# A change to a kernel

A Trainium2 kernel in raw Bass. Each change is traced through the code before it is run; then its result is given, and at the end why.

## The inputs

From the reference program:

~~~python
D_MODEL = 1024
BATCH = 1
SEQ = 1024
DEPTH = 1
D_MIX = 2 * D_MODEL
D_POOL = D_MIX // 2
D_MLSTM = D_MIX - D_POOL
POOL_WINDOWS = (2, 4, 8, 16)
N_POOL_GROUPS = len(POOL_WINDOWS)
POOL_GROUP_DIM = D_POOL // N_POOL_GROUPS
N_HEADS = 4
HEAD_DIM = D_MLSTM // N_HEADS
QKV_BLOCK = 4
N_QKV_BLOCKS = D_MLSTM // QKV_BLOCK
CONV_WIDTH = 5
CHUNK = 128
N_DIRS = 2
EPS = 1e-6
NEG_INF = -1e30
D_MIX_2 = D_MODEL
HEAD_DIM_2 = 64
W_A = D_MIX_2 // 4
W_B = D_MIX_2 // 4
W_C = D_MIX_2 - W_A - W_B
N_HEADS_A = W_A // HEAD_DIM_2
N_Q_HEADS = W_C // HEAD_DIM_2
GQA_GROUP = 4
N_KV_HEADS = N_Q_HEADS // GQA_GROUP
KV_W = N_KV_HEADS * HEAD_DIM_2
CONV_WIDTH_2 = 31
CONV_PAD = CONV_WIDTH_2 // 2
WINDOW = 128
BLOCK = 128
N_BUCKETS = 32
MAX_DISTANCE = 128
LN_EPS = 1e-5
NEG_INF_2 = -1e30
DEEPNORM_ALPHA = (2 * DEPTH) ** 0.25
DEEPNORM_BETA = (8 * DEPTH) ** -0.25
SPLITS = (W_A, W_A, W_A,
          W_B, W_B, W_B,
          W_C, KV_W, KV_W, W_C)
_drawn_inputs = setup_inputs
def setup_inputs(seed=0):
    out = dict(first_inputs(seed))
    for name, value in second_inputs(seed + 1).items():
        if name != "x":
            out[name + "_2"] = value
    return out
def setup_inputs(seed=0):
    import zlib
    import numpy as np
    out = dict(_drawn_inputs(seed))
    spreads = {}
    factors = {'conv_b': 3.953,
     'ln_in_b_2': 2.77,
     'gmlp_ln_g_2': 8.0,
     'gmlp_ln_b_2': 53.043,
     'b_spatial_2': 6.273,
     'conv_b_2': 8.0,
     'conv_ln_g_2': 8.0,
     'conv_ln_b_2': 39.963,
     'attn_sink_2': 64.0,
     'rel_bias_2': 5.475,
     'post_ln_b_2': 2.737}
    for name, (base, spread) in spreads.items():
        noise = np.random.default_rng([zlib.crc32(name.encode()), seed]).standard_normal(out[name].shape)
        drawn = base * np.exp(spread * noise) if base else spread * noise
        out[name] = __import__('jax').numpy.asarray(drawn.astype(out[name].dtype))
    for name, factor in factors.items():
        out[name] = (out[name] * factor).astype(out[name].dtype)
    return out
~~~

## The kernel

This version passes the check below. Parts that the changes do not touch are left out, as marked.

~~~python
from contextlib import ExitStack
import numpy as np
import concourse.bass as bass
from concourse import mybir
F32 = mybir.dt.float32
F32R = mybir.dt.float32r
ALU = mybir.AluOpType
ACT = mybir.ActivationFunctionType
AX_X = mybir.AxisListType.X
P = 128
S = 1024
D = 1024
NT = S // P
KT = D // P
HALF = 512
CW = 256
# ... lines 17 to 20 left out
PAD = 16
XPAD = S + 2 * PAD
# ... lines 23 to 30 left out
GPAD = S + 2 * PAD2
# ... lines 32 to 47 left out
def shape_constants():
# ... lines 49 to 54 left out
    for g, w in enumerate(WINDOWS):
        left = (w - 1) // 2
        right = w - 1 - left
        t = np.concatenate([np.arange(8), np.arange(S - 8, S)])
        count = np.minimum(t + right, S - 1) - np.maximum(t - left, 0) + 1
# ... lines 60 to 82 left out
def build(nc, I, out):
# ... lines 84 to 116 left out
    sources = {
        "w_in": I["w_in"][0], "w_out_pool": I["w_out"][0][0:D, :], "w_out_m": I["w_out"][0][D:2 * D, :],
        "w_in_2": I["w_in_2"][0], "w_out_2": I["w_out_2"][0],
    }
    x_v = I["x"][0].rearrange("(t p) d -> p t d", p=P)
    out_v = out[0].rearrange("(t p) d -> p t d", p=P)
    hpool_d = nc.dram_tensor("hpool", [P, NT, D], F32).ap()
    smz_d = nc.dram_tensor("smz", [P, KT, S], F32).ap()
# ... lines 125 to 130 left out
    with ctx:
# ... lines 132 to 142 left out
        wraw = sb("wraw", [P, KT, CW])
        whi = [sb(f"whi{i}", [P, KT, CW], F32R) for i in range(2)]
        wlo = [sb(f"wlo{i}", [P, KT, CW], F32R) for i in range(2)]
        SL = KT * S
        (u_hi, u_lo, qT0, qT1, kt0, kt1, v0, v1, ST0, ST1, Wb, yt1, tmpj, smzb, h2, Q, y2a, _q, y2b, glu, _h, agb) = region(
            2 * SL,
            [("u_hi", [P, KT, S], F32R), ("u_lo", [P, KT, S], F32R)],
            [("qT0", [P, 2, S], F32), ("qT1", [P, 2, S], F32),
             ("kt0", [P, NT, HD], F32), ("kt1", [P, NT, HD], F32),
             ("v0", [P, NT, AUG], F32), ("v1", [P, NT, AUG], F32),
             ("ST0", [P, NT, P], F32), ("ST1", [P, NT, P], F32), ("Wb", [P, 2, P], F32),
             ("yt1", [P, HALF], F32), ("tmpj", [P, 2, AUG], F32),
             ("smzb", [P, HALF], F32)],
            [("h2", [P, NT, D], F32), ("Q", [P, 4, NT * CW], F32)],
            [("y2a", [P, 4, 2, S], F32R), ("_q", [P, 2, NT * CW], F32), ("y2b", [P, 2, 2, S], F32R)],
            [("glu", [P, 2, GPAD], F32), ("_h", [P, 6 * S - 2 * GPAD - 4], F32), ("agb", [P, 2, S], F32)],
        )
        xr, yp_hi, um, ym_hi, x2_hi, res = region(
            SL, [("xr", [P, NT, D], F32)], [("yp_hi", [P, KT, S], F32R)], [("um", [P, KT, S], F32)],
            [("ym_hi", [P, KT, S], F32R)], [("x2_hi", [P, KT, S], F32R)], [("res", [P, NT, D], F32)])
        yp_lo, cc, ym_lo, x2_lo, y2c = region(
# ... lines 164 to 169 stand in the diff
        cacc = gated[2]
        def y2(j, part):
            if j < 4:
# ... lines 173 to 179 stand in the diff
         rif, rl, rb, r4, rz, rp, rpc, rms8, rn,
         _y, gob, lgb, lbb, sqj,
         kA, kB, vt, qT2, rbias, sp, pT,
         _a, wsr, wsT, sg, bb, bsb,
         pog, pob) = region(
            8976,
# ... lines 186 to 192 stand in the diff
            [("hc0", [P, NT, HD], F32), ("Pm", [P, 2, P], F32), ("kwb", [P, 2, HD], F32), ("bdh", [P, 2, P], F32),
             ("Amat", [P, KT, P], F32), ("hc1", [P, NT, HD], F32), ("Cst", [P, 2, 2, AUG], F32),
             ("tmpi", [P, 2, AUG], F32), ("yt0", [P, HALF], F32),
             ("gs", [P, 2, 2, NH, NT], F32), ("nM", [ROWS, P], F32), ("cols", [P, 5, ROWS], F32)],
            [("rif", [ROWS, 2, P], F32), ("rl", [ROWS, P], F32), ("rb", [ROWS, P], F32),
             ("r4", [ROWS, 4, P], F32), ("rz", [ROWS, P], F32), ("rp", [ROWS, 2], F32),
             ("rpc", [ROWS, 4], F32), ("rms8", [36, 4, NT], F32), ("rn", [ROWS, ROWS], F32)],
            [("_y", [P, 4, HALF], F32), ("gob", [P, D], F32), ("lgb", [P, D], F32), ("lbb", [P, D], F32),
             ("sqj", [P, HALF], F32)],
            [("kA", [P, S], F32), ("kB", [P, S], F32), ("vt", [P, NT, P], F32), ("qT2", [P, 2, S], F32),
             ("rbias", [P, 4, BAND], F32), ("sp", [P, 2, 2, SPW], F32), ("pT", [P, 2, BAND], F32)],
            [("_a", [P, 5 * S], F32), ("wsr", [P, 4, P], F32), ("wsT", [P, 4, P], F32), ("sg", [P, 2, HALF], F32),
             ("bb", [P, 2, P], F32), ("bsb", [P, 2, P], F32)],
            [("pog", [P, D], F32), ("pob", [P, D], F32)],
        )
        hcs, tmps = (hc0, hc1), (tmpi, tmpj)
        gsum = cva[:, 0, :]
        yts = (yt0, yt1)
# ... lines 211 to 219 left out
        ones = sb("ones", [P, P])
        eps = sb("eps", [P, 1])
        ss = sb("ss", [P, NT])
        v1_ = sb("v1_", [P, NT])
        sd = sb("sd", [P, NT])
        rs = sb("rs", [P, NT])
        bn = sb("bn", [P, NT, 2, 6])
        mv = sb("mv", [P, NT, 2])
        den = sb("den", [P, 2, 2])
        sink = sb("sink", [P, 8])
        nsink = sb("nsink", [P, 8])
        nm = sb("nm", [P, 2, 2])
        v2_ = sb("v2_", [P, NT])
        ssb = sb("ssb", [P, NT])
        nmr = sb("nmr", [P, NT])
        smx = sb("smx", [P, 2, 2])
        rcx = sb("rcx", [P, 2, 2])
        bank = [ctx.enter_context(nc.psum_tensor(f"bank{i}", [P, 512], F32)) for i in range(4)]
# ... lines 238 to 244 stand in the diff
            "t_vec t_x t_gemm t_mix t_bt t_gate t_rows t_hw t_st t_upd t_inter "
            "t_intra t_h t_x2 t_sp t_cv t_vt t_sc t_pt t_pv "
# ... lines 247 to 253 stand in the diff
        ).split()
        s = {n: sem(n) for n in names}
        l_x = [sem(f"l_x{i}") for i in range(NT)]
        block = ctx.enter_context(nc.Block())
        def unit(n):
            h, p, d = n // 16, n % 16 // 2, n % 2
            ck = p if d == 0 else NT - 1 - p
            return h, p, d, ck, d * 32 + h * 8 + ck
        def upd_of(h, p, d):
            return h * 14 + p * 2 + d
        FILL = {m: (m,) for m in range(12)}
        TURN = {7: 0, 9: 1, 11: 2, 13: 3}
        GATE_MUL = {16 * h + m + 2: 4 * (h - 1) + i for h in range(1, NH) for m, i in TURN.items()}
        GATE_LOW = {16 * h + m + 3: 4 * (h - 1) + i for h in range(1, NH) for m, i in TURN.items()}
        def feature_tile(w, i):
            return (i % 2, i // 2) if w in (W_POOL, W_BA, W_BB, W_Q1) else (i // 2, i % 2)
        def head_quarter(n):
            return (2 * (n // 4) + n % 2, n % 4 // 2) if n >= 12 else (n // 2, n % 2)
# ... lines 272 to 292 left out
        def _(sp_):
            def wt(w):
# ... lines 295 to 297 left out
                if layout == "o":
                    k = c // 2 * HALF
                    sp_.dma_start(wraw[:, :, :].rearrange("p (k b) n -> p k (b n)", b=2), sources[name][k:k + HALF, :].rearrange("(k p) n -> p k n", p=P)
                                  [:, :, c % 2 * HALF:(c % 2 + 1) * HALF]).then_inc(s["l_wraw"], 16)
                    return
                sp_.dma_start(wraw[:, :, :], sources[name].rearrange("(k p) n -> p k n", p=P)
                              [:, :, c * CW:(c + 1) * CW]).then_inc(s["l_wraw"], 16)
            sp_.dma_start(xr[:, 0, :], x_v[:, 0, :]).then_inc(l_x[0], 16)
            sp_.dma_start(cst[:, :], I["cst"]).then_inc(s["l_cst"], 16)
# ... lines 307 to 312 left out
            for n, (name, i) in enumerate(rows):
                sp_.dma_start(vrow[8 * n + 8:8 * n + 16, :], I[name][i].rearrange("(j p) -> j p", p=P)
                              ).then_inc(s["l_rows"], 16)
            sp_.dma_start(vrow[V_CW:V_CW2, :], I["conv_w"][0].rearrange("k (j p) -> (k j) p", p=P)
                          ).then_inc(s["l_rows"], 16)
            o = V_CW2
            sp_.dma_start(vrow2[0:62, :], I["conv_w_2"][0].rearrange("k (j p) -> (k j) p", p=P)
                          ).then_inc(s["l_rows"], 16)
            sp_.dma_start(vrow2[V_CB2 - o:V_CB2 - o + 2, :], I["conv_b_2"][0].rearrange("(j p) -> j p", p=P)
                          ).then_inc(s["l_rows"], 16)
            for name, at in (("gmlp_ln_g_2", V_GG), ("gmlp_ln_b_2", V_GB), ("conv_ln_g_2", V_LG),
                             ("conv_ln_b_2", V_LB)):
                sp_.dma_start(vrow2[at - o:at - o + 2, :], I[name][0].rearrange("(j p) -> j p", p=P)
                              ).then_inc(s["l_rows"], 16)
            sp_.dma_start(msk[:, :, :], I["masks"]).then_inc(s["l_mask"], 16)
            sp_.dma_start(hot[:, :], I["hot"]).then_inc(s["l_hot"], 16)
            sp_.wait_ge(s["g_init"], 1)
            sp_.dma_start(relw[0:32, :], I["rel_bias_2"]).then_inc(s["l_hot"], 16)
            for n, name in enumerate(("w_q", "w_k", "w_v")):
                sp_.dma_start(wn[:, n, :, :], I[name][0].rearrange("(j b) i o -> (b i) j o", b=32)
                              ).then_inc(s["l_wn"], 16)
            sp_.dma_start(gbias[:, :, :], I["b_gates"][0].partition_broadcast(P)).then_inc(s["l_gb"], 16)
            sp_.dma_start(sink[:, :], I["attn_sink_2"][0].partition_broadcast(P)).then_inc(s["l_gb"], 16)
            wt(1)
# ... lines 337 to 346 stand in the diff
                    sp_.wait_ge(s["o_rel"], 16)
                    sp_.dma_start(rel_d, bass.AP(row_t, 0, [[RELS, 8], [0, P], [1, RELS]])).then_inc(s["o_band"], 16)
            sp_.wait_ge(s["v_ylo"], 16)
            sp_.wait_ge(s["t_mix"], 16)
            def rows_h(q):
                return slice(4 * q, 4 * q + 4)
            def cols_h(half):
                return slice(half * HALF, (half + 1) * HALF)
            def load_h(half, q):
                sp_.dma_start(hst[:, rows_h(q), :], x_v[:, rows_h(q), cols_h(half)]).then_inc(s[f"l_xh{q}"], 16)
            def store_h(half, q):
                sp_.wait_ge(s["v_hp"], 16 * half + 8 + 4 * q + 4)
                sp_.dma_start(hpool_d[:, rows_h(q), cols_h(half)], hst[:, rows_h(q), :]).then_inc(s[f"o_h{q}"], 16)
            for q in range(2):
                load_h(0, q)
            wt(W_OP + 2)
            for q in range(2):
                store_h(0, q)
# ... lines 365 to 372 left out
            for d in range(2):
                sp_.dma_start(wg[:, :, d, :], I["w_gates"][0, d].rearrange("(c p) g -> p c g", p=P)
                              ).then_inc(s["l_wg"], 16)
            for w in range(W_OP + 6, W_MZ + 2):
                wt(w)
            for n in range(16):
                sp_.wait_ge(s["a_mz"], n + 1)
# ... lines 380 to 408 left out
            for n in range(12):
                if n == 0:
                    sp_.wait_ge(s["t_gate"], 1)
                    sp_.wait_ge(s["a_c"], KT)
# ... lines 413 to 422 left out
            sp_.wait_ge(s["a_W"], NU)
# ... lines 424 to 428 left out
            sp_.dma_start(gob[:, :], I["norm_out_g"].partition_broadcast(P)).then_inc(s["l_ln"], 16)
            sp_.dma_start(lgb[:, :], I["ln_in_g_2"].partition_broadcast(P)).then_inc(s["l_ln"], 16)
            sp_.wait_ge(s["t_h"], 16)
            sp_.dma_start(lbb[:, :], I["ln_in_b_2"].partition_broadcast(P)).then_inc(s["l_ln"], 16)
# ... lines 433 to 441 left out
            sp_.dma_start(wsr[:, :, :], I["w_spatial_2"][0].rearrange("h i j -> i h j")).then_inc(s["l_rows2"], 16)
            for h in range(4):
                sp_.dma_start(bsb[64 * (h % 2):64 * (h % 2) + 64, h // 2, :],
                              I["b_spatial_2"][0, h].partition_broadcast(64)).then_inc(s["l_rows2"], 16)
# ... lines 446 to 475 left out
            sp_.dma_start(pog[:, :], I["post_ln_g_2"].partition_broadcast(P)).then_inc(s["l_po"], 16)
            sp_.dma_start(pob[:, :], I["post_ln_b_2"].partition_broadcast(P)).then_inc(s["l_po"], 16)
# ... lines 478 to 489 left out
        def _(g_):
            def split(w):
                g_.wait_ge(s["l_wraw"], 16 * (w + 1))
# ... lines 493 to 497 left out
                g_.tensor_tensor(wlo[w % 2][:, :, :], wraw[:, :, :], whi[w % 2][:, :, :].bitcast(F32),
                                 ALU.subtract).then_inc(s["w_lo"], 1)
# ... lines 500 to 502 left out
            g_.memset(px[:, :, 0:PAD], 0.0).then_inc(s["g_init"], 1)
            g_.memset(px[:, :, PAD + S:XPAD], 0.0).then_inc(s["g_init"], 1)
            g_.wait_ge(s["v_xn"], 4)
            g_.wait_ge(s["w_hi"], 1)
            for part in range(4):
                ks = slice(2 * part, 2 * part + 2)
                g_.tensor_tensor(wlo[0][:, ks, :], wraw[:, ks, :], whi[0][:, ks, :].bitcast(F32), ALU.subtract
# ... lines 510 to 513 left out
            g_.wait_ge(s["l_wn"], 48)
            g_.wait_ge(s["l_cst"], 16)
# ... lines 516 to 553 left out
            def gate_low(n):
                j, nh = head_quarter(n)
                sl = slice(nh * HALF, (nh + 1) * HALF)
                y = yts[n % 2][:, :] if n < 12 else yt_last(n - 12)
                g_.wait_ge(s["a_ymhi"], n + 1)
                g_.tensor_tensor(ym_lo[:, j, sl], y, ym_hi[:, j, sl].bitcast(F32), ALU.subtract
                                 ).then_inc(s["g_ymlo"], 1)
            def units(h):
                g_.wait_ge(s["a_hq"], 12 * h + 8)
                g_.wait_ge(s["v_cols"], 1)
                for n in range(16 * h, 16 * h + 16):
                    _, _, _, ck, _ = unit(n)
                    if n % 16 == 0:
                        g_.wait_ge(s["a_st"], 2 * (h + 1))
                    g_.wait_ge(s["a_W"], n + 1)
# ... lines 569 to 584 left out
            g_.wait_ge(s["l_mask"], 16)
# ... lines 586 to 594 left out
            def gain(t, half):
                g_.wait_ge(s["l_ln"], 48)
                g_.wait_ge(s["a_ss2"], NT * half + t + 1)
                sl = slice(half * HALF, (half + 1) * HALF)
# ... lines 599 to 609 left out
            g_.memset(glu[:, :, PAD2 + S:GPAD], 0.0).then_inc(s["g_init"], 1)
            g_.wait_ge(s["l_gb"], 32)
# ... lines 612 to 615 left out
            def split_part(w, part):
                if part == 0:
                    g_.wait_ge(s["l_wraw"], 16 * (w + 1))
                    g_.wait_ge(s["t_gemm"], done(w - 2))
                ks = slice(2 * part, 2 * part + 2)
# ... lines 621 to 623 left out
                ins = g_.tensor_tensor(wlo[w % 2][:, ks, :], wraw[:, ks, :], whi[w % 2][:, ks, :].bitcast(F32),
                                       ALU.subtract)
# ... lines 626 to 660 left out
        def _(pe):
# ... lines 662 to 677 left out
            def three(ps, pairs_hi_lo, k, nk):
                (ah, al), (bh, bl) = pairs_hi_lo
                pe.matmul(ps, al, bh, start=(k == 0), stop=False)
                pe.matmul(ps, ah, bl, start=False, stop=False)
                return pe.matmul(ps, ah, bh, start=False, stop=(k == nk - 1))
            def group(w, i, hi, lo, name, value, ks=range(KT), ps=None, whole=True, part=0, parts=1):
# ... lines 684 to 694 left out
                for k in ks:
                    if k >= nk:
                        break
                    if layout == "f":
                        mt, nh = feature_tile(w, i)
                        c, t = slice(mt * P, (mt + 1) * P), slice(nh * HALF, (nh + 1) * HALF)
                        mm = three(ps[:, :], ((wh[:, k, c], wl[:, k, c]), (hi[:, k, t], lo[:, k, t])), k, KT)
                    elif layout == "o":
                        j, t = plan[w][1] // 2 * 4 + k, slice(i * P, (i + 1) * P)
                        mm = three(ps[:, :], ((hi(j)[:, t], lo(j)[:, t]), (wh[:, k, :], wl[:, k, :])),
                                   part * nk + k, parts * nk)
                    else:
                        c, t = slice(0, CW), slice(i * P, (i + 1) * P)
                        mm = three(ps[:, 0:CW],
# ... lines 709 to 712 left out
            pe.wait_ge(s["l_cst"], 16)
            pe.wait_ge(s["l_g"], 16)
# ... lines 715 to 732 left out
            ps = ring_g("a_px", 1)
            for k in range(KT):
# ... lines 735 to 739 left out
                group(0, 0, u_hi, u_lo, "a_px", 1, ks=range(k, k + 1), ps=ps, whole=False)
            group(0, 1, u_hi, u_lo, "a_px", 2)
# ... lines 742 to 744 left out
            ps = ring_g("a_px", 3)
            for k in range(KT):
                pe.wait_ge(s["v_ulo"], KT + k + 1)
                group(0, 2, u_hi, u_lo, "a_px", 3, ks=range(k, k + 1), ps=ps)
                if k + 3 < KT:
                    turn_x(k + 3)
            for g in range(4):
                for i in range(0 if g else 3, 4):
                    group(2 * g, i, u_hi, u_lo, "a_px", 4 * g + i + 1)
                if g == 0:
                    pe.wait_ge(s["l_rows"], 16 * 11)
                    ps = ring_x("v_vec", 2)
                    pe.transpose(ps[:, 0:V_CW2], vrow[:, :], cst[0:V_CW2, C_ID:C_ID + V_CW2])
                    pe.transpose(ps[:, V_CW2:V_N], vrow2[:, :], cst[0:V_N - V_CW2, C_ID:C_ID + V_N - V_CW2]
                                 ).then_inc(s["t_vec"], 1)
                    pe.wait_ge(s["l_hot"], 32)
                    ps = ring_x("a_rel", 1)
# ... lines 762 to 776 stand in the diff
            pe.wait_ge(s["v_ylo"], 8)
            for q in range(4):
                if q == 1:
                    pe.wait_ge(s["v_ylo"], 16)
                for i in range(NT):
                    n = 8 * q + i + 1
                    group(W_OP + q, i, pool_hi, pool_lo, "v_hp", n,
                          ps=ring_x("v_hp", n) if q == 0 and i >= 4 else None)
            for i in range(4):
                group(W_MX, i, u_hi, u_lo, "a_um", i + 1)
            for n in range(3):
                for i in range(4):
                    group(W_MX + n + 1, i, u_hi, u_lo, "a_um", 4 * n + 4 + i + 1)
                for b in range(2):
                    ps = ring_x("a_bt", 2 * n + b + 1)
                    for i in range(4):
                        pe.wait_ge(s["g_bd"], KT * n + 4 * b + i + 1)
                        mm = pe.transpose(ps[:, i * P:(i + 1) * P], bd[:, 4 * b + i, :], idn)
                    mm.then_inc(s["t_bt"], 1)
            for i in range(4):
                group(W_MZ, i, u_hi, u_lo, "a_mz", i + 1)
                if i == 1:
                    pe.wait_ge(s["a_bt"], 6)
                    pe.wait_ge(s["l_wg"], 32)
                    ps = ring_x("a_bt", 7)
# ... lines 802 to 809 left out
                    for b in range(2):
                        ps = ring_x("a_bt", 8 + b)
# ... lines 812 to 815 left out
            pe.wait_ge(s["a_bt"], 7)
            pe.wait_ge(s["a_c"], KT)
            for nh in range(2):
                ps = ring_x("a_bt", 10 + nh)
# ... lines 820 to 825 left out
            for i in range(4):
                group(W_MZ + 1, i, u_hi, u_lo, "a_mz", 4 + i + 1)
                if i == 1:
                    pe.wait_ge(s["a_bt"], 11)
# ... lines 830 to 834 left out
            for i in range(4):
                group(W_MZ + 2, i, u_hi, u_lo, "a_mz", 8 + i + 1)
# ... lines 837 to 843 left out
            for i in range(4):
                group(W_MZ + 3, i, u_hi, u_lo, "a_mz", 12 + i + 1)
# ... lines 846 to 849 left out
            def headwise(h, i):
                n, i = i // 4, i % 4
                if n == 0:
                    m, nh = i // 2, i % 2
                    ps = fill("a_hq", 12 * h + i + 1)
                    mm = pe.matmul(ps[:, :], Amat[:, 2 * h + m, :], cc[:, 2 * h + m, nh * HALF:(nh + 1) * HALF],
                                   start=True, stop=True)
                else:
                    ps = fill("a_hq", 12 * h + 4 * n + i + 1)
                    if n == 2 and i == 0:
                        pe.wait_ge(s["g_bdh"], 2 * h + 2)
                    for b in range(4):
                        t, m = 2 * i + b // 2, b % 2
                        tt = slice(t * P, (t + 1) * P)
# ... lines 864 to 869 left out
            def scores(h, b):
                pe.wait_ge(s["a_hq"], 12 * h + 4)
                ps = fill("a_st", 2 * h + b + 1)
                for i in range(4):
                    t = slice((4 * b + i) * P, (4 * b + i + 1) * P)
# ... lines 875 to 878 left out
            def turn_h(h, i):
# ... lines 880 to 882 left out
                if h < NH - 1:
                    ps = fill("a_t1", n + 1)
# ... lines 885 to 890 left out
            def units(h):
                q, v = qTs[h % 2], vs[h % 2]
                pe.wait_ge(s["a_hq"], 12 * h + 12)
                pe.wait_ge(s["v_hw"], 2)
                for n in range(16 * h, 16 * h + 16):
                    _, p, d, ck, r = unit(n)
                    if p:
                        i = upd_of(h, p - 1, d)
                        pe.wait_ge(s["v_C"], 2 * i + 2)
                        ps = take(0, "a_tmp", i + 1)
# ... lines 901 to 927 left out
            pe.wait_ge(s["a_r"], 6)
# ... lines 929 to 1120 left out
        def _(ve):
# ... lines 1122 to 1129 left out
            def scale_x(t):
                ve.wait_ge(s["a_sd"], t + 2)
# ... lines 1132 to 1134 left out
            def low_u(n):
                hf, j = n // 8, n % 8
                sl = slice(hf * HALF, (hf + 1) * HALF)
                ps = filled(ve, "t_x", n + 1, "v_ulo", n + 1)
                ve.wait_ge(s["a_uhi"], n + 1)
                ve.scalar_tensor_tensor(u_lo[:, j, sl], ps[:, :], VT[:, V_G + j:V_G + j + 1],
                                        u_hi[:, j, sl].bitcast(F32), ALU.mult, ALU.subtract
                                        ).then_inc(s["v_ulo"], 1)
            for t in range(4):
                scale_x(t)
            ps = filled(ve, "t_vec", 1, "v_vec", 1)
            ve.tensor_copy(VT[:, 0:8], ps[:, 0:8]).then_inc(s["v_vec"], 1)
            ve.wait_ge(s["v_vec"], 1)
            for n in range(8):
                low_u(n)
            for t in range(4, NT):
                scale_x(t)
            for n in range(8, 16):
                low_u(n)
            ps = filled(ve, "t_vec", 2, "v_vec", 2)
            ve.tensor_copy(VT[:, 8:V_N], ps[:, 8:V_N]).then_inc(s["v_vec"], 1)
            ve.wait_ge(s["v_vec"], 2)
            ve.wait_ge(s["l_cst"], 16)
# ... lines 1158 to 1163 stand in the diff
                for m in range(2):
                    src, width = px[:, m, :], XPAD
                    for step in range(g + 1):
                        dst = (pta, ptb)[step % 2]
                        sh = 1 << step
                        width -= sh
                        chain(ve.tensor_tensor(dst[:, 0:width], src[:, 0:width], src[:, sh:sh + width], ALU.add))
                        src = dst
                    tot = src[:, PAD - left:PAD - left + S]
                    e = C_EDGE + 16 * g
                    chain(ve.tensor_tensor(tot[:, 0:8], tot[:, 0:8], cst[:, e:e + 8], ALU.mult))
# ... lines 1175 to 1181 stand in the diff
                        n = 4 * g + i
                        dt, nh = i // 2, i % 2
                        ps = filled(ve, "t_mix", n + 1, "v_yr", n + 1)
                        ve.wait_ge(s["a_yhi"], max(n - 1, 1)) if n >= 2 else None
                        ve.scalar_tensor_tensor(yr[:, n % 2, :], ps[:, :], VT[:, V_PS + 2 * g + dt:V_PS + 2 * g + dt + 1],
                                                sz[:, dt, nh * HALF:(nh + 1) * HALF], ALU.mult, ALU.mult
                                                ).then_inc(s["v_yr"], 1)
                    if i:
                        n = 4 * g + i - 1
                        dt, nh = (i - 1) // 2, (i - 1) % 2
                        sl = slice(nh * HALF, (nh + 1) * HALF)
                        ve.wait_ge(s["a_yhi"], n + 1)
                        ve.tensor_tensor(yp_lo[:, 2 * g + dt, sl], yr[:, n % 2, :],
                                         yp_hi[:, 2 * g + dt, sl].bitcast(F32), ALU.subtract
                                         ).then_inc(s["v_ylo"], 1)
                        ve.wait_ge(s["v_ylo"], n + 1)
            for q in range(4):
                for t in range(NT):
# ... lines 1200 to 1208 left out
            for j in range(KT):
                h, m = j // 2, j % 2
                ve.wait_ge(s["a_um"], 4 * h + 2 * m + 2)
                if j >= 2:
                    ve.wait_ge(s["a_c"], j - 1)
# ... lines 1214 to 1216 left out
                for q in (0, 1, 3, 4):
                    sh = q - mid
                    a0, a1 = max(0, -sh), S - max(0, sh)
# ... lines 1220 to 1225 left out
            ve.wait_ge(s["l_gb"], 32)
# ... lines 1227 to 1234 left out
            def rows_stage():
                fw, bw = slice(0, 32), slice(32, 64)
# ... lines 1237 to 1247 left out
                ve.wait_ge(s["a_r"], 2)
                chain(ve.scalar_tensor_tensor(rif[:, 1, :], rif[:, 1, :], 0.0, rl[:, :], ALU.min, ALU.subtract))
                scans(rb, rif[:, 1, :], rz, 0.0, ALU.add, ALU.add)
                chain(ve.tensor_tensor(r4[:, 3, :], rif[:, 0, :], rb[:, :], ALU.subtract))
# ... lines 1252 to 1257 left out
                for d, step in ((0, 1), (1, -1)):
                    r = slice(32 * d, 32 * d + 4)
# ... lines 1260 to 1267 left out
                ve.tensor_tensor(rb[:, :], nM[:, :], rb[:, :], ALU.subtract).then_inc(s["v_r"], 1)
            def decays():
                ve.wait_ge(s["a_r"], 6)
# ... lines 1271 to 1283 left out
            def roots(h):
                ve.wait_ge(s["a_sd"], 1 + NT + h + 1)
# ... lines 1286 to 1289 left out
            def norm_h(h, t):
                hc = hcs[h % 2]
                ve.tensor_scalar(hc[:, t, :], hc[:, t, :], mv[:, t, 0:1], rs[:, t:t + 1],
                                 ALU.subtract, ALU.mult).then_inc(s["v_hn"], 1)
            def mix_y(h, i):
                n = 4 * h + i
                j = V_MH + head_quarter(n)[0]
                if h == NH - 1:
                    ps = filled(ve, "t_h", n + 1, "v_y1", 12 + 2 * i + 1)
                    ve.wait_ge(s["a_t1"], n + 1)
# ... lines 1300 to 1306 left out
                ve.wait_ge(s["a_t1"], n + 1)
# ... lines 1308 to 1335 left out
            def total(h, n):
                _, p, d, _, _ = unit(n)
                ps = filled(ve, "t_intra", n + 1, "v_h", n + 1)
                if p:
                    ve.wait_ge(s["a_tmp"], upd_of(h, p - 1, d) + 1)
# ... lines 1341 to 1430 left out
            def tile_centre(t):
                chain(ve.scalar_tensor_tensor(h2[:, t, :], h2[:, t, :], mv[:, t, 0:1], lgb[:, :],
                                              ALU.subtract, ALU.mult))
            def tile_scale(t):
                ve.wait_ge(s["a_sd"], 1 + NT + NH + t + 1)
# ... lines 1436 to 1438 left out
            def low_x2(n):
                hf, j = n // 8, n % 8
                sl = slice(hf * HALF, (hf + 1) * HALF)
                ps = filled(ve, "t_x2", n + 1, "v_x2lo", n + 1)
                ve.wait_ge(s["a_x2hi"], n + 1)
                ve.tensor_tensor(x2_lo[:, j, sl], ps[:, :], x2_hi[:, j, sl].bitcast(F32), ALU.subtract
# ... lines 1445 to 1488 left out
            def conv2(q0, q1):
                for q in range(q0, q1):
                    for m in range(2):
                        src, acc = glu[:, m, q:q + S], wide[m][:, :]
# ... lines 1493 to 1500 left out
            def row_roots(value):
# ... lines 1502 to 1505 left out
                ve.wait_ge(s["a_sd"], 1 + value)
                chain(ve.reciprocal(rs[:, :], sd[:, :]))
            def low_y2(n):
                src, j, hf = y_tile(n)
                sl = slice(hf * HALF, (hf + 1) * HALF)
                ve.wait_ge(s["a_y2hi"], n + 1)
                ve.tensor_tensor(y2(j, 1)[:, sl], src, y2(j, 0)[:, sl].bitcast(F32), ALU.subtract
# ... lines 1513 to 1519 left out
            for t in range(NT):
                ve.tensor_scalar(xn[:, t, :], xn[:, t, :], mv[:, t, 0:1], rs[:, t:t + 1],
                                 ALU.subtract, ALU.mult).then_inc(s["v_ln2"], 1)
# ... lines 1523 to 1528 left out
            for n in range(4):
                m, sl = n // 2, slice(n % 2 * HALF, (n % 2 + 1) * HALF)
# ... lines 1531 to 1552 left out
            def cv_tile(t):
                ps = filled(ve, "t_cv", t // 2 + 1, "v_ln2", NT + t // 2 * 2 + 2)
                return ps[:, t % 2 * CW:(t % 2 + 1) * CW]
# ... lines 1556 to 1559 left out
            for t in range(NT):
                ve.tensor_scalar(cn[:, t, :], cv_tile(t), mv[:, t, 0:1], rs[:, t:t + 1],
                                 ALU.subtract, ALU.mult).then_inc(s["v_ln2"], 1)
# ... lines 1563 to 1632 left out
            def final_norm(t):
# ... lines 1634 to 1638 left out
                mark(ve.scalar_tensor_tensor(res[:, t, :], res[:, t, :], mv[:, t, 0:1], pog[:, :],
                                             ALU.subtract, ALU.mult))
                ve.wait_ge(s["v_chain"], count[0])
                ve.wait_ge(s["a_sd"], 1 + 2 * NT + NH + 2 + t + 1)
# ... lines 1643 to 1661 left out
        def _(ac):
            def root(dst, src):
                ac.activation(dst, src, ACT.Sqrt).then_inc(s["a_sd"], 1)
            ac.wait_ge(s["g_init"], 2)
            root(sd[:, 0:1], ones[:, 0:1])
            ac.dma_start(vrow[0:8, :], I["norm_in_g"][0].rearrange("(j p) -> j p", p=P)).then_inc(s["l_g"], 16)
            ac.wait_ge(s["a_sd"], 1)
            def square_x(t):
                ac.wait_ge(l_x[t], 16)
                if t:
                    ac.wait_ge(s["a_ss"], t)
                ac.activation(junk[:, :], xr[:, t, :], ACT.Square, accum_out=ss[:, t:t + 1]).then_inc(s["a_ss"], 1)
            def root_x(t):
                ac.wait_ge(s["a_ss"], t + 1)
                ac.activation(sd[:, t:t + 1], ss[:, t:t + 1], ACT.Sqrt, scale=1.0 / D, bias=eps[:, 0:1]
                              ).then_inc(s["a_sd"], 1)
            def high_u(n):
                hf, j = n // 8, n % 8
                ps = filled(ac, "t_x", n + 1, "v_ulo", n + 1)
                ac.activation(u_hi[:, j, hf * HALF:(hf + 1) * HALF], ps[:, :], ACT.Copy,
                              scale=VT[:, V_G + j:V_G + j + 1]).then_inc(s["a_uhi"], 1)
            def pooled(g, i):
                m, nh = feature_tile(2 * g, i)
                ps = filled(ac, "t_gemm", first[2 * g] + i + 1, "a_px", 4 * g + i + 1)
                ac.activation(px[:, m, PAD + nh * HALF:PAD + (nh + 1) * HALF], ps[:, :], ACT.Copy
                              ).then_inc(s["a_px"], 1)
            ac.wait_ge(s["g_init"], 3)
            for t in range(4):
                square_x(t)
                root_x(t)
            ac.wait_ge(s["l_wraw"], 16)
            ac.activation(whi[0][:, :, :], wraw[:, :, :], ACT.Copy).then_inc(s["w_hi"], 1)
            ac.wait_ge(s["v_vec"], 1)
            for n in range(8):
                high_u(n)
            for t in range(4, NT):
                square_x(t)
                root_x(t)
            for n in range(8, 16):
                high_u(n)
            pooled(0, 0)
            pooled(0, 1)
# ... lines 1704 to 1709 stand in the diff
                    ps = filled(ac, "t_vec", 3, "a_rel", 1)
                    ac.activation(relst[:, :], ps[0:8, :], ACT.Copy).then_inc(s["a_rel"], 1)
                    ac.wait_ge(s["o_rel"], 16)
                else:
                    ac.wait_ge(s["v_yr"], 4 * g)
                for i in range(4):
# ... lines 1716 to 1721 stand in the diff
                    ac.activation(yp_hi[:, 2 * g + i // 2, (i % 2) * HALF:(i % 2 + 1) * HALF], yr[:, n % 2, :],
                                  ACT.Copy).then_inc(s["a_yhi"], 1)
            def conv_silu(j):
                ac.wait_ge(s["v_conv"], j + 1)
                ac.activation(cc[:, j, :], cva[:, j % 2, :], ACT.Silu).then_inc(s["a_c"], 1)
            def bt_copy(n):
                for b in range(2):
                    ps = filled(ac, "t_bt", 2 * n + b + 1, "a_bt", 2 * n + b + 1)
                    ac.activation(bt[:, n, 4 * b:4 * b + 4, :], ps[:, :].rearrange("p (j c) -> p j c", j=4), ACT.Copy
                                  ).then_inc(s["a_bt"], 1)
            for h in range(NH):
                for i in range(4):
                    m, nh = i // 2, i % 2
                    ps = filled(ac, "t_gemm", first[W_MX + h] + i + 1, "a_um", 4 * h + i + 1)
                    ac.activation(um[:, 2 * h + m, nh * HALF:(nh + 1) * HALF], ps[:, :], ACT.Copy
                                  ).then_inc(s["a_um"], 1)
                    if h and i == 1:
                        conv_silu(2 * h - 2)
# ... lines 1740 to 1744 left out
            for n in range(16):
# ... lines 1746 to 1748 left out
                ps = filled(ac, "t_gemm", first[W_MZ] + n + 1, "a_mz", n + 1)
                if n >= 2:
                    ac.wait_ge(s[f"o_mz{n % 2}"], 16 * (n // 2))
                ac.activation(mzs[:, n % 2, :], ps[:, :], ACT.Silu).then_inc(s["a_mz"], 1)
                if n == 1:
                    ps = filled(ac, "t_bt", 7, "a_bt", 7)
                    ac.wait_ge(s["g_init"], 6)
                    ac.activation(ga[:, :, 0:16], ps[:, 0:2 * P].rearrange("p (j g) -> p j g", j=16), ACT.Copy
                                  ).then_inc(s["a_bt"], 1)
                    for b in range(2):
                        ps = filled(ac, "t_bt", 8 + b, "a_bt", 8 + b)
                        ac.activation(Amat[:, 4 * b:4 * b + 4, :], ps[:, :].rearrange("p (j c) -> p j c", j=4),
                                      ACT.Copy, scale=HD ** -0.5).then_inc(s["a_bt"], 1)
                if n == 3:
                    for nh in range(2):
                        ps = filled(ac, "t_bt", 10 + nh, "a_bt", 10 + nh)
                        ac.activation(gsum[:, nh * HALF:(nh + 1) * HALF], ps[:, :], ACT.Copy).then_inc(s["a_bt"], 1)
                if n == 9:
                    ac.wait_ge(s["v_rif"], 2)
                    ac.activation(rl[:, :], rl[:, :], ACT.Exp, scale=-1.0).then_inc(s["a_r"], 1)
                    ac.wait_ge(s["a_r"], 1)
                    ac.activation(rl[:, :], rl[:, :], ACT.Ln, bias=1.0).then_inc(s["a_r"], 1)
            def evac_features(h, i):
# ... lines 1772 to 1776 left out
                ps = filled(ac, "t_hw", 12 * h + i + 1, "a_hq", 12 * h + i + 1)
                pv = ps[:, :].rearrange("p (t c) -> p t c", t=2)
                t = 2 * (i % 4)
                if i < 4:
                    m, nh = i // 2, i % 2
                    ac.activation(qTs[h % 2][:, m, nh * HALF:(nh + 1) * HALF], ps[:, :], ACT.Copy
                                  ).then_inc(s["a_hq"], 1)
                elif i < 8:
                    ac.activation(kts[h % 2][:, t:t + 2, :], pv, ACT.Copy).then_inc(s["a_hq"], 1)
                else:
                    ac.activation(vs[h % 2][:, t:t + 2, 0:HD], pv, ACT.Copy).then_inc(s["a_hq"], 1)
            def evac_scores(h, b):
                if h >= 2:
                    ac.wait_ge(s["g_P"], 16 * (h - 1))
                ps = filled(ac, "t_st", 2 * h + b + 1, "a_st", 2 * h + b + 1)
                ac.activation(STs[h % 2][:, 4 * b:4 * b + 4, :], ps[:, :].rearrange("p (c t) -> p c t", c=4), ACT.Copy
                              ).then_inc(s["a_st"], 1)
            def spread(q):
                r0, r1 = unit(2 * q)[4], unit(2 * q + 1)[4]
                if q >= 4:
                    ac.wait_ge(s["a_W"], 2 * q - 6)
# ... lines 1798 to 1802 left out
            def weight(n):
# ... lines 1804 to 1808 left out
                ac.activation(Wb[:, n % 2, :], brd(q)[:, d, :], ACT.Exp, bias=cols[:, 3, r:r + 1]
                              ).then_inc(s["a_W"], 1)
            def turned_h(n):
# ... lines 1812 to 1814 left out
                ps = filled(ac, "t_h", n + 1, "a_t1", n + 1)
                ac.activation(yts[n % 2][:, :], ps[:, :], ACT.Copy, scale=VT[:, j:j + 1]).then_inc(s["a_t1"], 1)
            def skip_part(n):
# ... lines 1818 to 1820 left out
                ac.activation(yt_last(n - 12), cc[:, j, nh * HALF:(nh + 1) * HALF], ACT.Copy,
                              scale=VT[:, V_SK + j:V_SK + j + 1]).then_inc(s["a_t1"], 1)
            def high_y(n):
# ... lines 1824 to 1830 left out
                ac.activation(ym_hi[:, j, nh * HALF:(nh + 1) * HALF], y, ACT.Copy).then_inc(s["a_ymhi"], 1)
# ... lines 1832 to 1836 left out
            def units(h):
                weight(16 * h)
                for n in range(16 * h, 16 * h + 16):
# ... lines 1840 to 1845 left out
                    if p:
                        i = upd_of(h, p - 1, d)
                        ps = filled(ac, "t_inter", i + 1, "a_tmp", i + 1)
                        if n >= 4:
                            ac.wait_ge(s["v_h"], n - 3)
                        ac.activation(tmps[p % 2][:, d, :], ps[:, 0:AUG], ACT.Copy, scale=cols[:, 0, r:r + 1]
                                      ).then_inc(s["a_tmp"], 1)
# ... lines 1853 to 1873 left out
            ac.activation(r4[:, 0, :], nM[:, :], ACT.Exp, bias=rpc[:, 0:1]).then_inc(s["a_r"], 1)
            ac.activation(r4[:, 1, :], rb[:, :], ACT.Exp).then_inc(s["a_r"], 1)
            ac.activation(r4[:, 2, :], r4[:, 3, :], ACT.Exp, bias=rpc[:, 1:2]).then_inc(s["a_r"], 1)
            ac.activation(rpc[:, 2:3], rpc[:, 0:1], ACT.Exp, bias=rpc[:, 1:2]).then_inc(s["a_r"], 1)
# ... lines 1878 to 1899 left out
            def high_x2(*ns):
                for n in ns:
                    hf, j = n // 8, n % 8
                    ps = filled(ac, "t_x2", n + 1, "v_x2lo", n + 1)
                    ac.activation(x2_hi[:, j, hf * HALF:(hf + 1) * HALF], ps[:, :], ACT.Copy
                                  ).then_inc(s["a_x2hi"], 1)
            def glu_part(w, i):
# ... lines 1907 to 1909 left out
                if w == W_BA:
                    ac.activation(glu[:, m, PAD2 + nh * HALF:PAD2 + (nh + 1) * HALF], ps[:, :], ACT.Copy
# ... lines 1912 to 1922 left out
            ac.wait_ge(s["l_wraw"], 16 * (W_2 + 1))
            ac.wait_ge(s["t_gemm"], done(W_2 - 2))
            ac.activation(whi[W_2 % 2][:, :, :], wraw[:, :, :], ACT.Copy).then_inc(s["w_hi"], 1)
# ... lines 1926 to 1942 left out
            for t in range(NT):
                ps = filled(ac, "t_gemm", first[W_AV] + t + 1, "a_av", t + 1)
                ac.activation(xn[:, t, :], ps[:, 0:CW], ACT.Gelu_apprx_tanh).then_inc(s["a_av"], 1)
            for n in range(4):
                ps = filled(ac, "t_gemm", first[W_KV] + n + 1, "a_k" if n < 2 else "a_vt", n % 2 + 1)
                sl = slice((n % 2) * HALF, (n % 2 + 1) * HALF)
                if n < 2:
                    ac.activation(kA[:, sl], ps[:, :], ACT.Copy).then_inc(s["a_k"], 1)
                else:
                    ac.activation(qT2[:, 0, sl], ps[:, :], ACT.Copy).then_inc(s["a_vt"], 1)
# ... lines 1953 to 1957 left out
            ac.activation(wsT[:, :, :], ps[:, :].rearrange("p (h i) -> p h i", h=4), ACT.Copy).then_inc(s["a_wsT"], 1)
            for b in range(2):
                ps = filled(ac, "t_vt", b + 2, "a_vt", 3 + b)
                ac.activation(vt[:, 4 * b:4 * b + 4, :], ps[:, :].rearrange("p (t c) -> p t c", t=4), ACT.Copy
                              ).then_inc(s["a_vt"], 1)
            def queries(w, i, value):
                m, nh = feature_tile(w, i)
                ps = filled(ac, "t_gemm", first[w] + i + 1, "a_q", value)
                ac.activation(qT2[:, m, nh * HALF:(nh + 1) * HALF], ps[:, :], ACT.Copy, scale=-HD2 ** -0.5
# ... lines 1967 to 1971 left out
            def high_y2(n):
# ... lines 1973 to 1977 left out
                ac.activation(y2(j, 0)[:, hf * HALF:(hf + 1) * HALF], src, ACT.Copy).then_inc(s["a_y2hi"], 1)
# ... lines 1979 to 2013 left out
            def turned(x):
# ... lines 2015 to 2018 left out
                ac.activation(pT[:, 0, 0:nb * P], ps[:, 0:nb * P], ACT.Copy).then_inc(s["a_pT"], 1)
# ... lines 2020 to 2042 left out
            for t in range(NT):
                ac.wait_ge(s["v_lnv"], NH + NT + 2 + t + 1)
                root(sd[:, t:t + 1], v1_[:, t:t + 1])
                if t < LATE_2:
                    ac.wait_ge(s["v_gain"], t + 1)
                    ac.activation(res[:, t, :], res[:, t, :], ACT.Copy, scale=rs[:, t:t + 1]).then_inc(s["a_out"], 1)
_INS = ['x', 'norm_in_g', 'w_in', 'pool_w', 'pool_scale', 'conv_w', 'conv_b', 'w_q', 'w_k', 'w_v', 'w_gates',
# ... lines 2050 to 2052 left out
def kernel(**inputs):
# ... lines 2054 to 2064 left out
    out = nc.dram_tensor("out_0", (1, S, D), F32, kind="ExternalOutput").ap()
# ... lines 2066 to 2068 left out
~~~

## The check

Each version is built for the chip and then run in the instruction-level simulator with its race detector on. The run must end, and the outputs must be finite and agree with the reference within bounds. A version can fail by a data race, a semaphore race, a deadlock, NaN or inf, wrong values, a read of memory that it has not written, or a refusal by the build. The simulator fills memory that was never written with NaN and refuses most reads of bytes that still belong to an earlier tile. The race detector takes semaphore waits and drains, with what follows from them, as order. Queue order serves between TensorE's matmuls and transposes, except in the row-tile case below; on another engine it does not order a compute instruction's write after an earlier compute instruction's read, whatever the distance. It also counts as data races, when nothing orders them, two engines on one PSUM bank and 32-partition quadrant, reads included; two matmuls from different row tiles of one tiling mode into one bank and quadrant; and two Pool instructions in which different Q7 cores both read or both write the same 16 partitions, the cores being counted from each operand's start partition. A wait on an engine's compute instruction covers its earlier compute instructions. Most reads of SBUF or PSUM bytes last written under another tensor's name are refused, padding included.

## Change 1, to the kernel above

~~~diff
--- before.py
+++ after.py
@@ -164,6 +164,7 @@
             SL, [("yp_lo", [P, KT, S], F32R)], [("cc", [P, KT, S], F32)],
             [("ym_lo", [P, KT, S], F32R)], [("x2_lo", [P, KT, S], F32R)], [("y2c", [P, 2, 2, S], F32R)])
         qTs, kts, vs, STs = (qT0, qT1), (kt0, kt1), (v0, v1), (ST0, ST1)
+        pxhi, pxlo = yp_hi[:, 6:8, :], yp_lo[:, 6:8, :]
         xn = Q[:, 0, :].rearrange("p (t c) -> p t c", t=NT)
         cn = Q[:, 3, :].rearrange("p (t c) -> p t c", t=NT)
         gated = [Q[:, q, :].rearrange("p (m s) -> p m s", m=2) for q in range(3)]
@@ -173,7 +174,7 @@
                 return y2a[:, (j + 2) % 4, part, :]
             return (y2b, y2c)[j // 2 - 2][:, j % 2, part, :]
         (_k, vrow, vrow2, junk, relst, hot,
-         px, pta, ptb, sz, yr, pw,
+         px, pta, ptb, sz, yr, pw, pwhi, pwlo,
          hst,
          cva, mzs, bd, bt, wg, ga,
          hc0, Pm, kwb, bdh, Amat, hc1, Cst, tmpi, yt0, gs, nM, cols,
@@ -186,7 +187,8 @@
             [("_k", [P, 4 * XPAD], F32), ("vrow", [V_CW2, P], F32), ("vrow2", [V_N - V_CW2, P], F32), ("junk", [P, D], F32),
              ("relst", [8, RELS], F32), ("hot", [33, RELS], F32)],
             [("px", [P, 2, XPAD], F32), ("pta", [P, XPAD], F32), ("ptb", [P, XPAD], F32),
-             ("sz", [P, 2, S], F32), ("yr", [P, 2, HALF], F32), ("pw", [P, 2, 2, CW], F32)],
+             ("sz", [P, 2, S], F32), ("yr", [P, 2, HALF], F32), ("pw", [P, 2, CW], F32),
+             ("pwhi", [P, 2, CW], F32R), ("pwlo", [P, 2, CW], F32R)],
             [("hst", [P, NT, HALF], F32)],
             [("cva", [P, 2, S], F32), ("mzs", [P, 2, HALF], F32), ("bd", [P, KT, P], F32),
              ("bt", [P, 3, KT, P], F32), ("wg", [P, 24, 2, 8], F32), ("ga", [P, 16, 32], F32)],
@@ -238,7 +240,7 @@
         wide = [ctx.enter_context(nc.psum_tensor(f"wide{m}", [P, S], F32)) for m in range(2)]
         bank += [wide[i // 2][:, i % 2 * 512:(i % 2 + 1) * 512] for i in range(4)]
         names = (
-            "l_wraw l_cst l_mask l_hot l_rows l_g l_wn l_gb l_wg l_pw0 l_pw1 l_xh0 l_xh1 l_h0 l_h1 l_h2 l_h3 "
+            "l_wraw l_cst l_mask l_hot l_rows l_g l_wn l_gb l_wg l_pw l_xh0 l_xh1 l_h0 l_h1 l_h2 l_h3 "
             "l_smz l_sml l_br0 l_br1 l_br2 l_br3 l_am l_ln l_rows2 l_rb0 l_rb1 l_kB l_po "
             "o_rel o_band o_h0 o_h1 o_mz0 o_mz1 o_sp0 o_sp1 o_out "
             "w_hi w_lo "
@@ -247,7 +249,7 @@
             "v_chain v_vec v_xn v_ulo v_px v_yr v_ylo v_hp v_glu v_conv v_gs v_r v_rif v_cols v_hw v_C "
             "v_tot v_h v_hn v_y1 v_h2 v_lnv v_nmr v_xh v_x2lo v_bnv v_ln2 v_ug v_sp v_yab v_cv2 v_s v_rc "
             "v_o v_cg v_pT v_y2lo v_r2 v_gain v_out "
-            "a_rel a_ss a_sd a_uhi a_px a_sz a_yhi a_um a_c a_mz a_bt a_r a_hq a_st a_W a_tmp a_t1 "
+            "a_rel a_ss a_sd a_uhi a_px a_mixhi a_sz a_yhi a_um a_c a_mz a_bt a_r a_hq a_st a_W a_tmp a_t1 "
             "a_ymhi a_ss2 a_x2hi a_q a_av a_wsT a_glu a_k a_f a_cs "
             "a_p a_pT a_cg a_y2hi a_vt a_out "
             "g_init g_bd g_bdh g_br g_P g_kw g_ymul g_ymlo g_gob g_out g_part g_nm g_sk"
@@ -337,10 +339,10 @@
             sp_.wait_ge(s["a_rel"], 1)
             sp_.dma_start(row_t.ap(), relst[:, :]).then_inc(s["o_rel"], 16)
             for g in range(4):
-                if g >= 2:
-                    sp_.wait_ge(s["t_mix"], 4 * (g - 1))
-                sp_.dma_start(pw[:, g % 2, :, :], I["pool_w"][0, g].rearrange("(k p) n -> p k n", p=P)
-                              ).then_inc(s[f"l_pw{g % 2}"], 16)
+                if g:
+                    sp_.wait_ge(s["v_px"], 5 * g - 4)
+                sp_.dma_start(pw[:, :, :], I["pool_w"][0, g].rearrange("(k p) n -> p k n", p=P)
+                              ).then_inc(s["l_pw"], 16)
                 for w in (2 * g + 2, 2 * g + 3):
                     wt(w)
                 if g == 0:
@@ -762,15 +764,13 @@
                     pe.matmul(ps[0:8, :], relw[:, :], hot[:, :], start=True, stop=True).then_inc(s["t_vec"], 1)
                 for i in range(4):
                     group(2 * g + 1, i, u_hi, u_lo, "a_sz", 4 * g + i + 1)
-                pe.wait_ge(s["v_px"], 2 * g + 2)
-                pe.wait_ge(s[f"l_pw{g % 2}"], 16 * (g // 2 + 1))
+                pe.wait_ge(s["v_px"], 5 * g + 5)
                 for i in range(4):
                     dt, nh = i // 2, i % 2
                     ps = ring_x("v_yr", 4 * g + i + 1)
+                    c, t = slice(dt * P, (dt + 1) * P), slice(nh * HALF, (nh + 1) * HALF)
                     for k in range(2):
-                        mm = pe.matmul(ps[:, :], pw[:, g % 2, k, dt * P:(dt + 1) * P],
-                                       px[:, k, PAD + nh * HALF:PAD + (nh + 1) * HALF],
-                                       start=(k == 0), stop=(k == 1))
+                        mm = three(ps[:, :], ((pwhi[:, k, c], pwlo[:, k, c]), (pxhi[:, k, t], pxlo[:, k, t])), k, 2)
                     mm.then_inc(s["t_mix"], 1)
             pool_hi = lambda j: yp_hi[:, j, :]
             pool_lo = lambda j: yp_lo[:, j, :]
@@ -1158,6 +1158,9 @@
             ve.wait_ge(s["g_init"], 5)
             k = 0
             for g in range(4):
+                ve.wait_ge(s["a_mixhi"], 3 * g + 1)
+                ve.tensor_tensor(pwlo[:, :, :], pw[:, :, :], pwhi[:, :, :].bitcast(F32), ALU.subtract
+                                 ).then_inc(s["v_px"], 1)
                 ve.wait_ge(s["a_px"], 4 * g + 4)
                 w = WINDOWS[g]
                 left = (w - 1) // 2
@@ -1175,7 +1178,11 @@
                     chain(ve.tensor_tensor(tot[:, S - 8:S], tot[:, S - 8:S], cst[:, e + 8:e + 16], ALU.mult))
                     ve.scalar_tensor_tensor(px[:, m, PAD:PAD + S], tot, 1.0 / w, px[:, m, PAD:PAD + S],
                                             ALU.mult, ALU.subtract).then_inc(s["v_px"], 1)
-                    ve.wait_ge(s["v_px"], 2 * g + m + 1)
+                    ve.wait_ge(s["v_px"], 5 * g + m + 2)
+                for m in range(2):
+                    ve.wait_ge(s["a_mixhi"], 3 * g + m + 2)
+                    ve.tensor_tensor(pxlo[:, m, :], px[:, m, PAD:PAD + S], pxhi[:, m, :].bitcast(F32), ALU.subtract
+                                     ).then_inc(s["v_px"], 1)
                 ve.wait_ge(s["a_sz"], 4 * g + 4)
                 for i in range(5):
                     if i < 4:
@@ -1704,6 +1711,8 @@
             for g in range(4):
                 if g:
                     ac.wait_ge(s["t_mix"], 4 * g)
+                ac.wait_ge(s["l_pw"], 16 * (g + 1))
+                ac.activation(pwhi[:, :, :], pw[:, :, :], ACT.Copy).then_inc(s["a_mixhi"], 1)
                 for i in range(0 if g else 2, 4):
                     pooled(g, i)
                 if g == 0:
@@ -1716,6 +1725,11 @@
                     m, nh = i // 2, i % 2
                     ps = filled(ac, "t_gemm", first[2 * g + 1] + i + 1, "a_sz", 4 * g + i + 1)
                     ac.activation(sz[:, m, nh * HALF:(nh + 1) * HALF], ps[:, :], ACT.Silu).then_inc(s["a_sz"], 1)
+                    if i < 2:
+                        ac.wait_ge(s["v_px"], 5 * g + i + 2)
+                        ac.activation(pxhi[:, i, :], px[:, i, PAD:PAD + S], ACT.Copy).then_inc(s["a_mixhi"], 1)
+                if g == 3:
+                    ac.wait_ge(s["t_mix"], 16)
                 for i in range(4):
                     n = 4 * g + i
                     ac.wait_ge(s["v_yr"], n + 1)
~~~

### Trace

1. The diff, hunk by hunk.
 - `pxhi, pxlo = yp_hi[:, 6:8, :], yp_lo[:, 6:8, :]`: two views, each [P, 2, S] F32R, of tensors in two regions.
 - Region unpack: names `pwhi`, `pwlo`.
 - Region list: `pw` becomes [P, 2, CW]; `pwhi`, `pwlo` are [P, 2, CW] F32R.
 - Names: `l_pw0 l_pw1` become `l_pw`; `a_mixhi` is added.
 - SP: the wait before the pool weight load becomes `v_px` 5g-4, with one buffer and one semaphore.
 - PE: the wait becomes `v_px` 5g+5; `three` runs over k = 0, 1.
 - VectorE: a `pwlo` subtract before the window sums, two `pxlo` subtracts after them, and the internal wait becomes 5g+m+2.
 - ScalarE: at the top of each g a wait on `l_pw` and a `pwhi` copy; after the first two silus a `pxhi` copy; at g = 3 a wait on `t_mix` 16.

2. Space. Old `pw` holds 2·2·256 = 1024 words per partition. The new three hold 512 each, 1536 words. This alternative was 2·1056 + 1056 + 1056 + 2048 + 1024 + 1024 = 8320 words and becomes 8832. The region is declared as 8976, so it fits, with 144 words to spare. `px` is still the first entry, at the same offset.

3. Operand legality. `three` gets `pwlo`/`pwhi` slices of 128 columns as stationary and 512 columns of `pxhi`/`pxlo` as moving, all F32R, as in the feature GEMMs. The output is `ps[:, :]`, 512 fp32, one bank. k = 0 starts with start=True on the first of the three products, and k = 1 ends with stop=True on the last. Six matmuls form one group, and only one has the start flag. That is a sound accumulation group.

4. Counts on `v_px`. Per g VectorE makes 1 (`pwlo`) + 2 (`px`) + 2 (`pxlo`) = 5.
 - g = 0: `pwlo` gives 1, `px` gives 2 and 3, `pxlo` gives 4 and 5. Its own wait is 5·0+m+2 = 2, 3. PE waits for 5. ScalarE waits for i+2 = 2, 3.
 - g = 1: `pwlo` gives 6, `px` 7 and 8, `pxlo` 9 and 10; PE waits for 10.
 - g = 3: 16, 17, 18, 19, 20; PE waits for 20.
 The values agree.

5. Counts on `a_mixhi`. Per g ScalarE makes `pwhi` = 3g+1, `pxhi` = 3g+2 and 3g+3. VectorE waits for 3g+1 and 3g+m+2. At g = 3 these are 10, 11, 12. They agree.

6. Is `pw` overwritten while still read? For g = 1 SP waits for `v_px` 1, the `pwlo` of g = 0, which itself waited for `a_mixhi` 1, the `pwhi` copy. Both readers are finished. For g = 3 the wait is 11 = `pwlo` of g = 2. `l_pw` has only one transfer in flight, because the next is issued after the previous one's reader ran.

7. Are `pwhi`, `pwlo`, `pxhi` and `pxlo` rewritten under PE? ScalarE at g ≥ 1 begins with `ac.wait_ge(s["t_mix"], 4 * g)`, so all matmuls of g-1 are done before `pwhi`. VectorE's `pwlo` and `pxlo` follow `a_mixhi` 3g+1 and inherit that order.

8. Do the views collide with pooled results? For g < 3 the results go to slabs 2g, 2g+1, at most 5. At g = 3 they go to slabs 6 and 7, and `ac.wait_ge(s["t_mix"], 16)` holds ScalarE until PE has read the views. VectorE writes `yp_lo` after `a_yhi` 13, so it is covered too.
 Can that wait starve PE? VectorE at g = 3 does n = 12 (needs `a_yhi` 11) and n = 13 (needs 12), reaching `v_yr` 14, then stops at `a_yhi` 13. PE's sixteenth group needs a `ring_x` bank; with at least two banks it needs at most `v_yr` 14. The body of `ring_x` is left out. No cycle follows from printed lines here.

9. `yp_hi` shares bytes with `xr`, and `pxhi` is now written at g = 0. ScalarE writes it after `v_px` 2. VectorE ran `scale_x` for all t and its later `low_u` work earlier in its program, and PE's turns precede `t_x`, which ScalarE's `high_u` waited for. The `xr` readers on ScalarE signalled `a_ss`, and VectorE depends on them. The first write is thus late enough as far as printed lines show.

10. The added wait at the top of g = 0 on ScalarE. Its stream there is: `pooled(0, 0)`, `pooled(0, 1)`, then in the g loop
 `ac.wait_ge(s["l_pw"], 16 * (g + 1))`, i.e. 16,
 the `pwhi` copy, `pooled(0, 2)`, `pooled(0, 3)`, and only then, under `if g == 0`, the copy `ac.activation(relst[:, :], ps[0:8, :], ACT.Copy).then_inc(s["a_rel"], 1)`.
 Who raises `l_pw`? Only SP's transfer into `pw[:, :, :]`. What stands before it on SP? `wt(1)`, then
 `sp_.wait_ge(s["a_rel"], 1)`,
 `sp_.dma_start(row_t.ap(), relst[:, :])`,
 then `for g in range(4):`, where g = 0 skips the `v_px` wait and issues the load. So SP issues the first pool weight load only after `a_rel` is 1.

11. Could `a_rel` reach 1 otherwise? The printed code has a single increment of it, the `relst` copy. `ring_x("a_rel", 1)` on PE and `filled(ac, "t_vec", 3, "a_rel", 1)` name it as the evacuation count of that copy. Since that copy stands behind the `l_pw` wait in ScalarE's own program, it cannot be issued first: a wait blocks its queue. In the earlier code ScalarE never waited for the pool weights and PE did so much later, after `a_rel`, so the order on SP was harmless.
 The cycle is: ScalarE waits for `l_pw` 16; SP waits for `a_rel` 1; `a_rel` comes from ScalarE after that wait. It holds at g = 0 on every schedule. No data value or timing enters.

12. How the others stall. PE, doing `group(0, i, ...)` and what follows, needs `a_px` evacuations that stop at 2. VectorE waits at `a_mixhi` 1. SP never loads weight 2. Nothing breaks the cycle.

13. Weighing. Counts, space, aliasing and the group flags hold as far as printed. The certain fault is the cycle of steps 10 and 11, met before any new matmul runs. None of the steps found a race ahead of it. The forecast is that the run will stop with ScalarE on `l_pw` and SP on `a_rel`: a deadlock.

Verdict before the run: it deadlocks (chance of passing: 2 in 100).

### Result

The version deadlocked.

~~~text
DeadlockException: Deadlock detected!
simulate(): machine quiescent with 53 timeline(s) still parked — deadlock:
  core 0 I-10866: parked on SemWait { wait: SyncWait { sync_type: semaphore, id: 109, ant_name: Some("l_pw"), wait_mode: sem_ge_imm, wait_value: Some(16), wait_reg: None }, receive_overhead_ns: 8 }
  core 0 I-1548: parked on SemWait { wait: SyncWait { sync_type: semaphore, id: 204, ant_name: Some("a_px"), wait_mode: sem_ge_imm, wait_value: Some(3), wait_reg: None }, receive_overhead_ns: 29 }
[cut]
~~~

## Trying a fix

Steps 10 and 11 found it: the message's `l_pw` wait for 16 is ScalarE's at g = 0, ahead of the `relst` copy on which SP's pool load depends. `pwhi` must follow that copy; moving it leaves SP's order alone. The cut list shows no second cause.

~~~diff
--- before.py
+++ after.py
@@ -1712,6 +1712,4 @@
                 if g:
                     ac.wait_ge(s["t_mix"], 4 * g)
-                ac.wait_ge(s["l_pw"], 16 * (g + 1))
-                ac.activation(pwhi[:, :, :], pw[:, :, :], ACT.Copy).then_inc(s["a_mixhi"], 1)
                 for i in range(0 if g else 2, 4):
                     pooled(g, i)
@@ -1722,4 +1720,6 @@
                 else:
                     ac.wait_ge(s["v_yr"], 4 * g)
+                ac.wait_ge(s["l_pw"], 16 * (g + 1))
+                ac.activation(pwhi[:, :, :], pw[:, :, :], ACT.Copy).then_inc(s["a_mixhi"], 1)
                 for i in range(4):
                     m, nh = i // 2, i % 2
~~~

ScalarE now raises `a_rel` before it waits for `l_pw`, so SP can issue the load. `pwhi` still follows `t_mix` 4g and precedes both `pxhi` copies, so every `a_mixhi` and `v_px` count stands, and no space changes. The remaining risk is a fault the deadlock hid: the `t_mix` 16 wait needs enough `ring_x` banks, likely four, and the slab views rest on orders partly left out. A pass is likely. Chance of passing: 86 in 100.

The patched version passed the check.

The run confirms that raising `a_rel` before the `l_pw` wait removes the cycle, and that nothing it hid fails the check; the patched version was not run on a chip. It is a cure and keeps the split. `pwhi` no longer comes before the pooled copies of its own g. Moving SP's first `pw` load ahead of its `a_rel` wait would break the cycle too, not run. The forecast's "likely four" banks is a guess about left-out lines.

## Why change 1 failed

The cycle comes from the code: an engine issues its program in order, and a wait holds what follows it. A chip would hang too; the Trainium skill's page Debugging Trainium Hangs lists unsatisfiable semaphore waits among the causes of hangs. Before the change the same SP order was safe, because only PE waited for the pool weights, after it had issued the product that the `relst` copy reads.

The trace in hindsight. Steps 10 and 11 decided it and hold, and step 12's stall at two pooled copies fits the other parked wait that is shown. The recounts hold: 8320 and 8832 words of 8976, five `v_px` and three `a_mixhi` per g, and 11 as the `pwlo` of g = 2.

Step 8 leaned on the unseen body of `ring_x`, and step 9 partly on left-out `xr` readers. The deadlock came before the accesses of both and tested neither. The patched version keeps the `pxhi` and `pxlo` views and the `t_mix` 16 wait and passes, which settles both for the simulator only.

To carry over. When an engine gains a wait on a load, find what the issuing queue waits for before it starts that load, and check that none of those increments stands behind the new wait, directly or through another engine, on any trip of a loop.
